# A change to a kernel

A Trainium2 kernel in Tile. Each change is traced through the code before it is run; then its result is given, and at the end why.

## The inputs

From the reference program:

~~~python
D_MODEL = 1024
BATCH = 1
SEQ = 512
DEPTH = 2
D_NSA = 512
D_LRU = 512
D_CONV = 512
D_MIX = D_NSA + D_LRU + D_CONV
HEAD_DIM = 64
N_HEADS = D_NSA // HEAD_DIM
N_KV = 2
N_REP = N_HEADS // N_KV
KV_W = N_KV * HEAD_DIM
L_CMP = 32
S_CMP = 16
CMP_HIDDEN = 256
L_SLC = 64
K_SEL = 16
WINDOW = 512
Q_BLOCK = 128
N_BRANCH = 3
ROPE_THETA = 10000.0
LRU_BLOCKS = 8
LRU_BLOCK_W = D_LRU // LRU_BLOCKS
LRU_CONV = 4
LRU_C = 8.0
CONV_K = 31
EPS = 1e-6
NEG = -1e30
FORCE = 1e4
COL_SIZES = (D_NSA, KV_W, KV_W, KV_W, KV_W, KV_W, KV_W, N_HEADS * N_BRANCH,
             D_NSA, D_LRU, D_LRU, D_CONV, D_CONV, D_CONV)
N_IN = D_NSA * 2 + KV_W * 6 + N_HEADS * N_BRANCH + D_LRU * 2 + D_CONV * 3
kernel_name = "hybrid_nsa_rglru_conformer_parallel"
_drawn_inputs = setup_inputs
def setup_inputs(seed: int = 0) -> dict:
    key = jax.random.key(seed)
    ks = jax.random.split(key, 24)
    f32 = jnp.float32
    nrm = lambda k, shape, s: jax.random.normal(k, shape, f32) * s
    u = jax.random.uniform(ks[13], (DEPTH, D_LRU), f32, 0.9, 0.999)
    sg = u ** (1.0 / LRU_C)
    lam = jnp.log(sg / (1.0 - sg))
    return {
        "x": jax.random.normal(ks[0], (BATCH, SEQ, D_MODEL), f32),
        "positions": jnp.broadcast_to(jnp.arange(SEQ, dtype=jnp.int32), (BATCH, SEQ)),
        "norm_g": 1.0 + nrm(ks[1], (DEPTH, D_MODEL), 0.02),
        "w_in": nrm(ks[2], (DEPTH, D_MODEL, N_IN), D_MODEL ** -0.5),
        "b_gate": nrm(ks[3], (DEPTH, N_HEADS * N_BRANCH), 0.02),
        "cmp_pos": nrm(ks[4], (DEPTH, 2, L_CMP, HEAD_DIM), 0.02),
        "cmp_w1": nrm(ks[5], (DEPTH, 2, L_CMP * HEAD_DIM, CMP_HIDDEN), (L_CMP * HEAD_DIM) ** -0.5),
        "cmp_w2": nrm(ks[6], (DEPTH, 2, CMP_HIDDEN, HEAD_DIM), CMP_HIDDEN ** -0.5),
        "lru_conv_w": nrm(ks[7], (DEPTH, LRU_CONV, D_LRU), LRU_CONV ** -0.5),
        "lru_conv_b": nrm(ks[8], (DEPTH, D_LRU), 0.02),
        "lru_w_a": nrm(ks[9], (DEPTH, LRU_BLOCKS, LRU_BLOCK_W, LRU_BLOCK_W), LRU_BLOCK_W ** -0.5),
        "lru_b_a": nrm(ks[10], (DEPTH, D_LRU), 0.02),
        "lru_w_i": nrm(ks[11], (DEPTH, LRU_BLOCKS, LRU_BLOCK_W, LRU_BLOCK_W), LRU_BLOCK_W ** -0.5),
        "lru_b_i": nrm(ks[12], (DEPTH, D_LRU), 0.02),
        "lru_lam": lam,
        "conv_dw_w": nrm(ks[14], (DEPTH, CONV_K, D_CONV), CONV_K ** -0.5),
        "conv_dw_b": nrm(ks[15], (DEPTH, D_CONV), 0.02),
        "conv_ln_g": 1.0 + nrm(ks[16], (DEPTH, D_CONV), 0.02),
        "conv_ln_b": nrm(ks[17], (DEPTH, D_CONV), 0.02),
        "conv_w_pw2": nrm(ks[18], (DEPTH, D_CONV, D_CONV), D_CONV ** -0.5),
        "w_out": nrm(ks[19], (DEPTH, D_MIX, D_MODEL), D_MIX ** -0.5),
        "final_g": 1.0 + nrm(ks[20], (D_MODEL,), 0.02),
    }
def setup_inputs(seed=0):
    import zlib
    import numpy as np
    out = dict(_drawn_inputs(seed))
    spreads = {}
    factors = {'norm_g': 4.4,
     'b_gate': 8.0,
     'cmp_pos': 8.0,
     'lru_b_a': 22.215,
     'lru_b_i': 8.0,
     'conv_dw_b': 4.775,
     'conv_ln_g': 8.0,
     'conv_ln_b': 8.0,
     'final_g': 8.762}
    for name, (base, spread) in spreads.items():
        noise = np.random.default_rng([zlib.crc32(name.encode()), seed]).standard_normal(out[name].shape)
        drawn = base * np.exp(spread * noise) if base else spread * noise
        out[name] = __import__('jax').numpy.asarray(drawn.astype(out[name].dtype))
    for name, factor in factors.items():
        out[name] = (out[name] * factor).astype(out[name].dtype)
    return out
~~~

## The kernel

This version passes the check below. Parts that the changes do not touch are left out, as marked.

~~~python
from contextlib import ExitStack
from types import SimpleNamespace
import concourse.bass as bass
import concourse.tile as tile
from concourse import mybir
from concourse._compat import with_exitstack
F32 = mybir.dt.float32
F32R = mybir.dt.float32r
BF16 = mybir.dt.bfloat16
I32 = mybir.dt.int32
AF = mybir.ActivationFunctionType
OP = mybir.AluOpType
AX = mybir.AxisListType
T = 512
DM = 1024
DEPTH = 2
NIN = 4376
EPS = 1e-6
BIG = 1e30
COL = dict(q=0, k_c=512, v_c=640, k_s=768, v_s=896, k_w=1024, v_w=1152, z_nsa=1304, u_lru=1816, z_lru=2328,
           glu_a=2840, glu_b=3352, z_conv=3864)
TWO_PI = 6.283185307179586
def split_two_pi():
    import numpy as np
    parts, rest = [], TWO_PI
    for _ in range(3):
        m = np.float32(rest)
        bits = np.array([m], np.float32).view(np.uint32) & np.uint32(0xFFFFF000)
        p = float(bits.view(np.float32)[0])
        parts.append(p)
        rest -= p
    return parts
LAST_ROWS = "s10 c s00 r30 s01 r20 d r10 t00 o0 t01 s11 v00 v01 r21 L N2 t10 W t11 r31 N3 o1 v10 v11 T2 r11 N1 r01 " \
            "T3 r00 N0 V2 T1 V3 T0 V1 V0"
START = "q3 c3 e3 p30 p31 q2 c2 w0 e2 t30 p20 t31 q1 p21 c1 w1 e1 t20 p10 t21 q0 p11 c0 w2 e0 t10 p00 t11 p01 t00 t01"
@with_exitstack
def tile_hybrid_trunk(ctx, tc, x_in, positions, norm_g, w_in, b_gate, cmp_pos, cmp_w1, cmp_w2, lru_conv_w,
                      lru_conv_b, lru_w_a, lru_b_a, lru_w_i, lru_b_i, lru_lam, conv_dw_w, conv_dw_b, conv_ln_g,
                      conv_ln_b, conv_w_pw2, w_out, final_g, inv_freq, out):
    nc = tc.nc
    ctx.enter_context(nc.allow_non_contiguous_dma(reason="small parameter vectors"))
    V, S, G, PE, SP = nc.vector, nc.scalar, nc.gpsimd, nc.tensor, nc.sync
    const = ctx.enter_context(tc.tile_pool(name="const", bufs=1))
    main = ctx.enter_context(tc.tile_pool(name="main", bufs=1))
    wpool = ctx.enter_context(tc.tile_pool(name="wpool", bufs=2))
    work = ctx.enter_context(tc.tile_pool(name="work", bufs=2))
    psum = ctx.enter_context(tc.tile_pool(name="psum", bufs=2, space=bass.MemoryType.PSUM))
    TAGS = dict(h=4, p=10, P=4, t=16)
    def big(name, dt=F32, tag="t"):
        return main.tile([128, 512], dt, name=name, tag=tag, bufs=TAGS[tag])
    def pair(name, dt=F32):
        return main.tile([128, 2, 512], dt, name=name, tag="p", bufs=TAGS["p"])
    def quad(name):
        return main.tile([128, 4, 512], F32R, name=name, tag="h", bufs=TAGS["h"])
    ident = const.tile([128, 128], F32, name="ident")
    identb = const.tile([128, 128], BF16, name="identb")
    zeros, one = (lambda z: (z[:, :192], z[0:1, 384:]))(big("zeros"))
    ones = const.tile([128, 1], F32, name="ones")
    mask = const.tile([128, 512], BF16, name="mask")
    maskb = mask[:, 384:]
    cmask = const.tile([128, 4, 32], BF16, name="cmask")
    seen = const.tile([128, 1], F32, name="seen")
# ... lines 63 to 65 left out
    power = const.tile([128, 1], F32, name="power")
# ... lines 67 to 76 left out
    fold = const.tile([124, 2, 32], F32, name="fold")
# ... lines 78 to 82 left out
    vcz = const.tile([128, 2, 2, 64], F32R, name="vcz")
    G.memset(vcz.bitcast(F32), 0.0)
    saved = [tc.dram_tile([128, 2, 512], F32, name=f"xs{t}") for t in range(4)]
    def load_x(l, X, order):
        for t in order:
            X[t] = pair(f"x{t}")
            SP.dma_start(out=X[t], in_=saved[t] if l else x_in[0, t * 128:(t + 1) * 128, :].rearrange(
                "p (a c) -> p a c", a=2))
        return X
    ctab = const.tile([128, 512], F32, name="ctab")
    stab = const.tile([128, 512], F32, name="stab")
    def rope_tables():
        c1, c2, c3 = split_two_pi()
        inv = const.tile([128, 2], F32, name="inv")
        SP.dma_start(out=inv, in_=inv_freq)
        pi = big("pi", I32)
        SP.dma_start(out=pi, in_=bass.AP(tensor=positions.tensor, offset=positions.offset, ap=[[0, 128], [1, 512]]))
        ang = big("ang")
        V.tensor_copy(ang, pi)
        V.tensor_scalar(ang, ang, inv[:, 0:1], None, op0=OP.mult)
        ki = big("ki", I32)
        V.tensor_scalar(ki, ang, 1.0 / TWO_PI, None, op0=OP.mult)
        kf = big("kf")
        V.tensor_copy(kf, ki)
        khi = big("khi", I32)
        V.tensor_scalar(khi, ki, 12, 12, op0=OP.arith_shift_right, op1=OP.arith_shift_left)
        kh = big("kh")
        V.tensor_copy(kh, khi)
        kl = big("kl")
        V.tensor_tensor(kl, kf, kh, op=OP.subtract)
        for c in (c1, c2, c3):
            for k in (kh, kl):
                V.scalar_tensor_tensor(ang, k, -c, ang, op0=OP.mult, op1=OP.add)
        V.tensor_scalar(ang, ang, 3.1415925, -3.1415925, op0=OP.min, op1=OP.max)
        S.activation(stab, ang, AF.Sin)
        V.tensor_scalar(stab, stab, inv[:, 1:2], None, op0=OP.mult)
        S.activation(ctab, ang, AF.Sin, scale=0.5)
        V.tensor_tensor(ctab, ctab, ctab, op=OP.mult)
        V.tensor_scalar(ctab, ctab, -2.0, 1.0, op0=OP.mult, op1=OP.add)
    def cast(out, in_):
        S.copy(out, in_)
    def lower(out, in_, hi, eng=None):
        (eng or V).tensor_tensor(out, in_, hi.bitcast(F32), op=OP.subtract)
    def raw_tile():
        return wpool.tile([128, 2048], F32, name="raw", tag="raw", bufs=2)
    def w_cols(l, *cols, rows=(0, 8)):
        k0, nk = rows
        n = sum(c[1] for c in cols)
        r = raw_tile()[:, :nk * n].rearrange("p (k c) -> p k c", k=nk)
        o = 0
        for c, m in cols:
            SP.dma_start(out=r[:, :, o:o + m],
                         in_=w_in[l, k0 * 128:(k0 + nk) * 128, c:c + m].rearrange("(k p) c -> p k c", p=128))
            o += m
        return r
    def w_tiles(l, name):
        for a in range(2):
            r = w_cols(l, (COL[name] + a * 256, 256))
            for i in range(2):
                yield w_pair(r, i * 128)
    def w_split(src, into=None):
        if into:
            hi, lo = into
        else:
            hi = wpool.tile([128, 1024], F32R, name="whi", tag="whi", bufs=3)
            lo = wpool.tile([128, 1024], F32R, name="wlo", tag="wlo", bufs=3)
            hi, lo = (w.rearrange("p (k c) -> p k c", k=src.shape[1]) for w in (hi, lo))
        cast(hi, src)
        lower(lo, src, hi)
        return hi, lo
    def w_pair(r, c0):
        parts = w_split(r[:, :, c0:c0 + 128])
        return [[part[:, k, :] for k in range(8)] for part in parts]
    turn = [0]
    def acc(wide=False):
        turn[0] += 1
        if wide and turn[0] % 2:
            return psum.tile([128, 512], F32, name="acc", tag="ps", bufs=3)
        return psum.tile([128, 512], F32, name="acc", tag="acc", bufs=2)
    def proj(Hh, Hl, w):
        p = acc(True)
        hi, lo = w
        n = 0
        for k in range(8):
            for w, h in ((hi, Hh), (hi, Hl), (lo, Hh)):
                PE.matmul(p, w[k], h[k], start=n == 0, stop=n == 23)
                n += 1
        return p
    def root_seed(y, v4):
        s = work.tile([128, 2], F32, name="nw", tag="nw", bufs=4)
        G.tensor_tensor(y, v4, power, op=OP.pow)
        V.tensor_scalar(s[:, 0:1], v4, -1.0, None, op0=OP.mult)
        return s
    def root_step(y, s):
        V.scalar_tensor_tensor(s[:, 1:2], y, s[:, 0:1], y, op0=OP.mult, op1=OP.mult)
        V.scalar_tensor_tensor(y, s[:, 1:2], 3.0, y, op0=OP.add, op1=OP.mult)
    def rsqrt(y, v4):
        root_step(y, root_seed(y, v4))
    def rms_norm(x, gb, name, last=False):
        y = pair(name)
        ss = work.tile([128, 4], F32, name="ss", tag="ss", bufs=4)
# ... lines 184 to 196 left out
    def load_g(ap):
        g = pair("g")
        SP.dma_start(out=g, in_=bass.AP(tensor=ap.tensor, offset=ap.offset, ap=[[0, 128], [512, 2], [1, 512]]))
        return g
    def opening(l, X):
# ... lines 202 to 204 left out
        WV, wv, hs, ss, sd = [None] * 8, [], {}, {}, {}
        def load_wv(*rows):
            wv.append(w_cols(l, (COL["v_s"], 128), (COL["v_w"], 152), rows=rows))
        def load_bg():
            o.bg = work.tile([128, 24], F32, name="bg", tag="bg", bufs=1)
            SP.dma_start(out=o.bg, in_=bass.AP(tensor=b_gate.tensor, offset=b_gate[l].offset, ap=[[0, 128], [1, 24]]))
        def loads():
            load_wv(0, 6)
            load_wv(6, 2)
            o.gb = load_g(norm_g[l])
            load_bg()
        def turned(t, n):
            p = psum.tile([128, 4, 128], F32, name="pt", tag="tr", bufs=2)
            for k in range(4):
                PE.transpose(p[:, k, :], hs[t][:, n, k * 128:(k + 1) * 128], ident)
            sl = slice(t * 128, (t + 1) * 128)
            o.last = [S.copy(H2[0][n][:, :, sl], p),
                      V.tensor_tensor(H2[1][n][:, :, sl], p, H2[0][n][:, :, sl].bitcast(F32), op=OP.subtract)]
        def value_weights(j):
            n = 3 if j < 2 else 2
            src = wv[j][:, :n] if len(wv) == 3 else wv[j // 2][:, 3 * j % 6:3 * j % 6 + n, :]
            hi, lo = (main.tile([128, 4 if j == 2 else 2, 512], F32R, name="wv",
                                tag=(f"kh{j}", f"kl{j}")[w] if j < 2 else f"qs{w}", bufs=1) for w in range(2))
            hi, lo = (w.rearrange("p a b -> p (a b)")[:, :n * 280].rearrange("p (k c) -> p k c", k=n) for w in (hi, lo))
            cast(hi, src)
            lower(lo, src, hi)
            WV[3 * j:3 * j + n] = [(hi[:, k], lo[:, k]) for k in range(n)]
        def norm(t):
            SP.dma_start(out=saved[t], in_=X[t])
            hs[t] = rms_norm(X[t], o.gb, "hnat", t == 0)
        def values(t):
            p = acc()
            sl = slice(t * 128, (t + 1) * 128)
            m = 0
            for k in range(8):
                for w, h in ((WV[k][0], o.Hh), (WV[k][0], o.Hl), (WV[k][1], o.Hh)):
                    PE.matmul(p[:, 0:280], h[k][:, sl], w, start=m == 0, stop=m == 23)
                    m += 1
            v = main.tile([128, 4, 2, 64], F32R, name="vv", tag="vv", bufs=4)
            pv = p[:, 0:256].rearrange("p (b d) -> p b d", b=4)
            S.copy(v[:, :, 0, :], pv)
            V.tensor_tensor(v[:, :, 1, :], pv, v[:, :, 0, :].bitcast(F32), op=OP.subtract)
            o.VV[t] = v
            gt = main.tile([128, 24], F32, name="gt", tag="gt", bufs=4)
            V.tensor_tensor(gt, p[:, 256:280], o.bg, op=OP.add)
            S.activation(gt, gt, AF.Tanh, scale=0.5)
            V.tensor_scalar(gt, gt, 0.5, 0.5, op0=OP.mult, op1=OP.add)
            o.GT[t] = gt
        def turned_tile(t):
            for n in range(2):
                turned(t, n)
        def weights():
            for j in range(3):
                value_weights(j)
# ... lines 259 to 270 left out
        gp = [psum.tile([128, 512], F32, name="acc", tag="ps", bufs=3) for n in range(2)]
        for n in range(2):
            PE.matmul(gp[n], one, grow[:, n * 512:(n + 1) * 512], start=True, stop=True)
        def squares(t):
            hs[t] = pair("hnat")
            ss[t] = work.tile([128, 4], F32, name="ss", tag="ss", bufs=4)
            S.activation(hs[t], X[t], AF.Square, accum_out=ss[t][:, 0:1])
        def seed(t):
            V.tensor_scalar(ss[t][:, 3:4], ss[t][:, 0:1], 4.0 / DM, 4.0 * EPS, op0=OP.mult, op1=OP.add)
            sd[t] = root_seed(ss[t][:, 2:3], ss[t][:, 3:4])
        def product(t, n):
            V.scalar_tensor_tensor(hs[t][:, n], X[t][:, n], ss[t][:, 2:3], gp[n], op0=OP.mult, op1=OP.mult)
        steps = dict(q=squares, c=seed, e=lambda t: root_step(ss[t][:, 2:3], sd[t]), p=product, t=turned, w=value_weights)
        with tc.manual_schedule(engines={mybir.EngineType.Activation, mybir.EngineType.DVE}):
            for step in START.split():
                steps[step[0]](*map(int, step[1:]))
        for t in (3, 2, 1, 0):
            values(t)
        return o
    def layer(l, X, o):
        Hh, Hl, VV, GT = o.Hh, o.Hl, o.VV, o.GT
        def chan(name, src2d, n):
            t = main.tile([128, 4, n], F32, name=name, tag=name, bufs=1)
            nat = big("nat")
            SP.dma_start(out=nat[:n], in_=src2d)
            p = psum.tile([128, 4, 32], F32, name="pt", tag="tr", bufs=2)
            for ct in range(4):
                PE.transpose(p[:, ct, :n], nat[:n, ct * 128:(ct + 1) * 128], ident[:n, :n])
            V.tensor_copy(t, p[:, :, :n])
            return t
        dww = chan("dww", conv_dw_w[l], 31)
        V.tensor_scalar(dww, dww, 0.5, None, op0=OP.mult)
        prm = main.tile([128, 4, 16], F32, name="prm", tag="prm", bufs=1)
        nat = big("nat")
        for i, a in enumerate((conv_dw_b, conv_ln_g, conv_ln_b, lru_conv_b, lru_b_a, lru_b_i, lru_lam)):
            SP.dma_start(out=nat[i:i + 1], in_=a[l:l + 1, :])
        SP.dma_start(out=nat[7:11], in_=lru_conv_w[l])
        pp = psum.tile([128, 4, 32], F32, name="pt", tag="tr", bufs=2)
        for ct in range(4):
            PE.transpose(pp[:, ct, :11], nat[:11, ct * 128:(ct + 1) * 128], ident[:11, :11])
        V.tensor_copy(prm[:, :, :11], pp[:, :, :11])
        DWB, LNG, LNB, LCB, LBA, LBI, LAM, LCW, CA, CN, HBA, HBI = 0, 1, 2, 3, 4, 5, 6, 7, 11, 12, 13, 14
        sp = work.tile([128, 4, 6], F32, name="sp", tag="sp", bufs=1)
        lam = prm[:, :, LAM]
        V.tensor_scalar(sp[:, :, 0], lam, -1.0, None, op0=OP.mult)
        V.tensor_tensor(sp[:, :, 1], lam, sp[:, :, 0], op=OP.min)
        S.activation(sp[:, :, 1], sp[:, :, 1], AF.Exp)
        V.tensor_scalar(sp[:, :, 2], sp[:, :, 1], 2.0, None, op0=OP.add)
        V.reciprocal(sp[:, :, 2], sp[:, :, 2])
        V.tensor_tensor(sp[:, :, 1], sp[:, :, 1], sp[:, :, 2], op=OP.mult)
        V.tensor_tensor(sp[:, :, 2], sp[:, :, 1], sp[:, :, 1], op=OP.mult)
        V.tensor_scalar(sp[:, :, 3], sp[:, :, 2], 1.0 / 17, None, op0=OP.mult)
        for c in (15, 13, 11, 9, 7, 5, 3):
            V.scalar_tensor_tensor(sp[:, :, 3], sp[:, :, 3], 1.0 / c, sp[:, :, 2], op0=OP.add, op1=OP.mult)
        V.scalar_tensor_tensor(sp[:, :, 3], sp[:, :, 3], 1.0, sp[:, :, 1], op0=OP.add, op1=OP.mult)
        V.tensor_scalar(sp[:, :, 4], sp[:, :, 0], 0.0, None, op0=OP.max)
        V.scalar_tensor_tensor(sp[:, :, 5], sp[:, :, 3], 2.0, sp[:, :, 4], op0=OP.mult, op1=OP.add)
        V.tensor_scalar(prm[:, :, CA], sp[:, :, 5], -4.0, None, op0=OP.mult)
        V.tensor_scalar(prm[:, :, CN], sp[:, :, 5], 4.0, None, op0=OP.mult)
        SG, CONV, KV, KH, KL, XC, R, IG, HL, QS, ZN, ML32, ZC, NT, SW, ML, MC = ([] for _ in range(17))
        MN = {}
        wab = []
        def conv_taps(ct, taps):
            u, a = CONV[ct]
            for j in taps:
                s = 30 - j
                V.scalar_tensor_tensor(a[:, s:], u[:, :T - s], dww[:, ct, j:j + 1], a[:, s:], op0=OP.mult, op1=OP.add)
        def halves(p, u, us, scale):
            S.activation(u, p, AF.Copy, scale=scale)
            for b in range(4):
                c = b ^ 1
                S.copy(us[b * 32:b * 32 + 32], u[c * 32:c * 32 + 32])
            V.tensor_tensor(u, u, ctab, op=OP.mult)
        def rope_pair(r, scale):
            u, us = pair("ru"), pair("rs")
            for i in range(2):
                halves(proj(Hh, Hl, w_pair(r, i * 128)), u[:, i], us[:, i], scale)
            V.tensor_tensor(us, us, stab.unsqueeze(1).to_broadcast([128, 2, 512]), op=OP.mult)
            V.tensor_tensor(u, u, us, op=OP.add)
            return u, us
        def split_pair(u, us):
            cast(us.bitcast(F32R), u)
            V.tensor_tensor(u.bitcast(F32R), u, us, op=OP.subtract)
            return us, u
        def out_weights(kt0, n, pairs=False):
            r = raw_tile().rearrange("p (k c) -> p k c", k=4)
            SP.dma_start(out=r, in_=w_out[l, kt0 * 128:(kt0 + 4) * 128, n * 512:(n + 1) * 512]
                         .rearrange("(k p) c -> p k c", p=128))
            W = []
            for k in (0, 2):
                hi, lo = w_split(r[:, k:k + 2], [pair("ow", F32R) for _ in range(2)] if pairs and k else None)
                W += [(hi[:, i], lo[:, i]) for i in range(2)]
            return W
        def out_rows(X, t, n, W, M):
            p = acc()
            mh, ml = M
            m = 0
            for k in range(4):
                for w, h in ((W[k][0], mh), (W[k][0], ml), (W[k][1], mh)):
                    PE.matmul(p, h[:, k], w, start=m == 0, stop=m == 11)
                    m += 1
            V.tensor_tensor(X[t][:, n], X[t][:, n], p, op=OP.add)
        def out_proj(X, kt0, M):
            for n in range(2):
                W = out_weights(kt0, n)
                for t in (3, 2, 1, 0):
                    out_rows(X, t, n, W, [m[:, :, t * 128:(t + 1) * 128] for m in M])
        KC = main.tile([128, 2, 2, 32], F32R, name="kc", tag="kc", bufs=1)
        KCH, KCL = KC[:, 0], KC[:, 1]
        def do_glu():
            wb, wa = w_tiles(l, "glu_b"), w_tiles(l, "glu_a")
            for c0 in range(0, 4, 2):
                for ct in (c0, c0 + 1):
                    p = proj(Hh, Hl, next(wb))
                    sg = big(f"sg{ct}")
                    S.activation(sg, p, AF.Tanh, scale=0.5)
                    SG.append(sg)
                for ct in (c0, c0 + 1):
                    p = proj(Hh, Hl, next(wa))
                    u = SG[ct]
                    V.scalar_tensor_tensor(u, u, 1.0, p, op0=OP.add, op1=OP.mult)
                    a = big(f"cv{ct}")
                    S.activation(a, u, AF.Identity, scale=dww[:, ct, 30:31], bias=prm[:, ct, DWB:DWB + 1])
                    CONV.append((u, a))
        KR, QR = [], []
        def do_k():
            KR.append(rope_pair(w_cols(l, (COL["k_s"], 128), (COL["k_w"], 128)), 1.0))
        def do_ks():
            hi, lo = split_pair(*KR[0])
            KH[:] = [main.tile([128, 2, 512], F32R, name=f"KH{g}", tag=f"kh{g}", bufs=1) for g in range(2)]
            KL[:] = [main.tile([128, 2, 512], F32R, name=f"KL{g}", tag=f"kl{g}", bufs=1) for g in range(2)]
            for g in range(2):
                for o in range(2):
                    SP.dma_start(out=KH[g][o * 64:o * 64 + 64].bitcast(F32), in_=hi[g * 64:g * 64 + 64])
                    SP.dma_start(out=KL[g][o * 64:o * 64 + 64].bitcast(F32), in_=lo[g * 64:g * 64 + 64])
        def do_kv():
            r = w_cols(l, (COL["k_c"], 256))
            for c in range(2):
# ... lines 409 to 411 left out
                if c == 0:
# ... lines 413 to 415 left out
                    V.tensor_tensor(dv, *(x.rearrange("p (m s) -> p m s", s=2) for x in (u, us)), op=OP.add)
                else:
                    S.copy(dv, p.rearrange("p (m s) -> p m s", s=2))
                KV.append(d)
        def do_lru_w():
            wab[:] = [big(f"wab{i}").rearrange("p (c j) -> p c j", c=4) for i in range(2)]
            for i, w in enumerate((lru_w_a, lru_w_i)):
                G.memset(wab[i], 0.0)
                for s in range(2):
                    SP.dma_start(out=wab[i][s * 64:s * 64 + 64, :, s * 64:s * 64 + 64],
                                 in_=w[l].rearrange("(c s) i j -> s i c j", s=2)[s])
        def u_lru(ct, w):
            p = proj(Hh, Hl, w)
            u = big("lu")
            S.copy(u, p)
            xc = big(f"xc{ct}")
            S.activation(xc, p, AF.Identity, scale=prm[:, ct, LCW + 3:LCW + 4], bias=prm[:, ct, LCB:LCB + 1])
            for j in range(3):
                s = 3 - j
                V.scalar_tensor_tensor(xc[:, s:], u[:, :T - s], prm[:, ct, LCW + j:LCW + j + 1], xc[:, s:],
                                       op0=OP.mult, op1=OP.add)
            XC.append(xc)
        def do_q():
            QS[:] = [main.tile([128, 4, 512], F32R, name=f"QS{o}", tag=f"qs{o}", bufs=1) for o in range(2)]
            for a in range(2):
                QR.append(rope_pair(w_cols(l, (COL["q"] + a * 256, 256)), -0.125))
        def do_qs(a):
            hi, lo = split_pair(*QR[a])
            for o in range(2):
                for part, half in ((hi, o), (lo, 1 - o)):
                    SP.dma_start(out=QS[o][half * 64:half * 64 + 64, a * 2:a * 2 + 2].bitcast(F32),
                                 in_=part[o * 64:o * 64 + 64])
        RP, GP = [], []
        def gate(ct):
            if ct == 0:
                V.tensor_scalar(prm[:, :, HBA:HBA + 2], prm[:, :, LBA:LBA + 2], 0.5, None, op0=OP.mult)
            if ct % 2 == 0:
                RP.append(pair("rr"))
                GP.append(pair("rg"))
            r, ig = RP[-1][:, ct % 2], GP[-1][:, ct % 2]
            p = acc()
            PE.matmul(p, wab[0][:, ct, :], XC[ct], start=True, stop=True)
            S.activation(r, p, AF.Tanh, scale=0.5, bias=prm[:, ct, HBA:HBA + 1])
            p = acc()
            PE.matmul(p, wab[1][:, ct, :], XC[ct], start=True, stop=True)
            S.activation(ig, p, AF.Tanh, scale=0.5, bias=prm[:, ct, HBI:HBI + 1])
            V.scalar_tensor_tensor(ig, ig, 1.0, XC[ct], op0=OP.add, op1=OP.mult)
# ... lines 463 to 466 left out
            V.scalar_tensor_tensor(r, sq, 1.0, r, op0=OP.add, op1=OP.mult)
            R.append(r)
            IG.append(ig)
        def do_scan():
            for ct in range(4):
                V.scalar_tensor_tensor(IG[ct], IG[ct], 0.5, R[ct], op0=OP.mult, op1=OP.mult)
                V.tensor_tensor_scan(XC[ct], XC[ct], IG[ct], 0.0, op0=OP.mult, op1=OP.add)
                HL.append(XC[ct])
        def z_nsa():
            for ct, w in enumerate(w_tiles(l, "z_nsa")):
                p = proj(Hh, Hl, w)
                if ct % 2 == 0:
                    ZN.append(pair("zn"))
                z = ZN[-1][:, ct % 2]
                S.activation(z, p, AF.Tanh, scale=0.5)
                V.scalar_tensor_tensor(z, z, 1.0, p, op0=OP.add, op1=OP.mult)
                yield
        def do_u_lru():
            for ct, w in enumerate(w_tiles(l, "u_lru")):
                u_lru(ct, w)
                if ct >= 2:
                    gate(ct - 2)
            for ct in range(4 - 2, 4):
                gate(ct)
            with tc.manual_schedule(engines={mybir.EngineType.Activation}):
                for rp in RP:
                    S.activation(rp, rp, AF.Sqrt)
        def z_lru():
            for ct, w in enumerate(w_tiles(l, "z_lru")):
                p = proj(Hh, Hl, w)
                z = big("z")
                S.activation(z, p, AF.Tanh, scale=0.5)
                V.scalar_tensor_tensor(z, z, 1.0, p, op0=OP.add, op1=OP.mult)
                V.scalar_tensor_tensor(HL[ct], z, 0.5, HL[ct], op0=OP.mult, op1=OP.mult)
                ML32.append(HL[ct])
                yield
        def do_z_conv():
            for ct, w in enumerate(w_tiles(l, "z_conv")):
                p = proj(Hh, Hl, w)
                z = big("zc")
                S.activation(z, p, AF.Tanh, scale=0.5)
                V.scalar_tensor_tensor(z, z, 1.0, p, op0=OP.add, op1=OP.mult)
                ZC.append(z)
        CMP = {}
        def do_prep(c):
            pos = work.tile([16, 128], F32, name="pos", tag="oe", bufs=1)
            SP.dma_start(out=pos, in_=cmp_pos[l, c].rearrange("(j s) d -> j (s d)", s=2))
            pt = psum.tile([128, 16], F32, name="pt", tag="tr", bufs=2)
            PE.transpose(pt, pos, ident[:16, :16])
            posT = work.tile([128, 16], F32, name="posT", tag="posT", bufs=1)
# ... lines 517 to 522 left out
            for hf in range(2):
# ... lines 524 to 528 left out
                M = pair("cMs", F32R).rearrange("p a b -> p (a b)")[:, :992].rearrange("p (j n) -> p j n", j=8)
# ... lines 530 to 532 left out
        def do_main(c, between):
# ... lines 534 to 536 left out
            ph = psum.tile([128, 256], F32, name="pt", tag="tr", bufs=2)
            for hf in range(2):
# ... lines 539 to 542 left out
                M = CMP[c, hf]
                for a in range(2):
                    hi, lo = w_split(r[:, 4 * a:4 * a + 4, :])
                    for k in range(4):
                        j = 4 * a + k
                        for w in (hi, lo):
                            PE.matmul(ph[:124], M[:, j], w[:, k], start=hf == 0 and j == 0 and w is hi,
                                      stop=hf == 1 and j == 7 and w is lo)
            hs = big("hs")[:124, :256]
            S.copy(hs, ph[:124])
            ph = psum.tile([128, 2, 64], F32, name="pt", tag="tr", bufs=2)
            for a in range(2):
                PE.matmul(ph[:, a], hs[:, a * 128:a * 128 + 128], fold.rearrange("p g n -> p (g n)"), start=True,
                          stop=True)
            hid = work.tile([128, 2, 64], F32, name="hid", tag="m")
            S.activation(hid, ph, AF.Tanh, scale=0.5)
            V.scalar_tensor_tensor(hid, hid, 1.0, ph, op0=OP.add, op1=OP.mult)
            if c == 0:
                pk = psum.tile([128, 2, 32], F32, name="pt", tag="tr", bufs=2)
                for a in range(2):
                    PE.matmul(pk.rearrange("p g n -> p (g n)"), w2[:, a].rearrange("p o d -> p (o d)"), hid[:, a, :],
                              start=a == 0, stop=a == 1)
                S.activation(KCH, pk, AF.Copy, scale=0.5)
                V.scalar_tensor_tensor(KCL, pk, 0.5, KCH.bitcast(F32), op0=OP.mult, op1=OP.subtract)
            else:
                pk = psum.tile([64, 64], F32, name="pt", tag="tr", bufs=2)
                for a in range(2):
                    PE.matmul(pk, hid[:, a, :], w2[:, a, 0, :], start=a == 0, stop=a == 1)
                for g in range(2):
                    b = slice(g * 32, g * 32 + 32)
# ... lines 573 to 576 left out
        def do_conv():
            for ct in range(4):
                conv_taps(ct, range(30))
        def do_ml():
            ML[:] = [quad("mlh"), quad("mll")]
            for ct in range(4):
                cast(ML[0][:, ct], ML32[ct])
                lower(ML[1][:, ct], ML32[ct], ML[0][:, ct])
        def do_ln():
            for t in range(4):
                p = psum.tile([128, 512], F32, name="pt", tag="tr", bufs=2)
                for ct in range(4):
                    PE.transpose(p[:, ct * 128:(ct + 1) * 128], CONV[ct][1][:, t * 128:(t + 1) * 128], ident)
                st = work.tile([128, 6], F32, name="st", tag="st")
                mv = work.tile([128, 4], F32, name="mv", tag="mv")
                V.bn_stats(st, p)
                V.bn_aggr(mv[:, 0:2], st)
                V.tensor_scalar(mv[:, 1:2], mv[:, 1:2], 4.0, 4.0 * EPS, op0=OP.mult, op1=OP.add)
                rsqrt(mv[:, 2:3], mv[:, 1:2])
                nt = big("nt")
                V.scalar_tensor_tensor(mv[:, 3:4], mv[:, 0:1], -1.0, mv[:, 2:3], op0=OP.mult, op1=OP.mult)
                S.activation(nt, p, AF.Identity, scale=mv[:, 2:3], bias=mv[:, 3:4])
                NT.append(nt)
            SWP = [[pair(f"sw{w}", F32R) for _ in range(2)] for w in range(2)]
            SW[:] = [[SWP[w][ct // 2][:, ct % 2] for w in range(2)] for ct in range(4)]
            for ct in range(4):
                p = psum.tile([128, 512], F32, name="pt", tag="tr", bufs=2)
                for t in range(4):
                    PE.transpose(p[:, t * 128:(t + 1) * 128], NT[t][:, ct * 128:(ct + 1) * 128], ident)
                y = big("y")
                s = big("s")
                S.activation(y, p, AF.Identity, scale=prm[:, ct, LNG:LNG + 1], bias=prm[:, ct, LNB:LNB + 1])
                S.activation(s, y, AF.Tanh, scale=0.5)
                V.scalar_tensor_tensor(s, s, 1.0, y, op0=OP.add, op1=OP.mult)
                cast(SW[ct][0], s)
                lower(SW[ct][1], s, SW[ct][0])
        def do_pw2():
            MC[:] = [quad("mch"), quad("mcl")]
            pw = None
            for ct in range(4):
                if ct % 2 == 0:
                    pw = [None] * 4
                    for a in range(2):
                        pwa = big("pwr").rearrange("p (k c) -> p k c", k=2)
                        SP.dma_start(out=pwa, in_=conv_w_pw2[l, a * 256:(a + 1) * 256, ct * 128:ct * 128 + 256]
                                     .rearrange("(k p) c -> p k c", p=128))
                        hi, lo = w_split(pwa, [big("pw", F32R).rearrange("p (k c) -> p k c", k=2) for _ in range(2)])
                        for k in range(2):
                            pw[a * 2 + k] = (hi[:, k], lo[:, k])
                p = acc()
                cs = slice((ct % 2) * 128, (ct % 2) * 128 + 128)
                m = 0
                for k in range(4):
                    for w, h in ((pw[k][0], SW[k][0]), (pw[k][0], SW[k][1]), (pw[k][1], SW[k][0])):
                        PE.matmul(p, w[:, cs], h, start=m == 0, stop=m == 11)
                        m += 1
                V.scalar_tensor_tensor(ZC[ct], ZC[ct], 0.25, p, op0=OP.mult, op1=OP.mult)
                cast(MC[0][:, ct], ZC[ct])
                lower(MC[1][:, ct], ZC[ct], MC[0][:, ct])
        def do_attn():
            GA = [GT[i].rearrange("p (h b) -> p h b", b=3) for i in range(4)]
            def compressed_weights(i):
                gates = GA[i]
                qs = slice(i * 128, (i + 1) * 128)
                pc = psum.tile([128, 4, 2, 2, 32], F32, name="pt", tag="tr", bufs=2)
                for h in range(8):
                    r, g = h % 4, h // 4
                    PE.matmul(pc[:, r, g], QS[h % 2][:, h // 2, qs], KC[:, :, g, :], start=h == 0, stop=False)
                pc = pc.rearrange("p r g w n -> p (r g) w n")
                PE.matmul(pc[:, :, 0, :], identb, cmask[:, i, :].unsqueeze(1).to_broadcast([128, 8, 32]), start=False,
                          stop=True)
                cs = work.tile([128, 8, 32], F32, name="cs", tag="cp")
                S.copy(cs, pc[:, :, 1, :])
                V.tensor_tensor(cs, pc[:, :, 0, :], cs, op=OP.add)
                sm = work.tile([128, 3, 8], F32, name="sm", tag="sm", bufs=4)
                V.tensor_reduce(sm[:, 0, :], cs, axis=AX.X, op=OP.min)
                cp = work.tile([128, 8, 32], F32, name="cp", tag="cp")
                G.tensor_tensor(cs, cs, sm[:, 0, :].unsqueeze(2).to_broadcast([128, 8, 32]), op=OP.subtract)
                S.activation(cp, cs, AF.Exp, scale=-1.0)
                V.tensor_reduce(sm[:, 1, :], cp, axis=AX.X, op=OP.add)
                V.reciprocal(sm[:, 2, :], sm[:, 1, :])
                rg = sm[:, 2, :].rearrange("p (r g) -> p r g", g=2)
                V.tensor_tensor(rg, rg, gates[:, :, 0].rearrange("p (g r) -> p r g", g=2), op=OP.mult)
                if i == 0:
                    V.tensor_scalar(sm[:, 2, :], sm[:, 2, :], seen, None, op0=OP.mult)
                V.tensor_tensor(cp, cp, sm[:, 2, :].unsqueeze(2).to_broadcast([128, 8, 32]), op=OP.mult)
                return cp
            def turned_compressed(cp):
                pt = psum.tile([128, 2, 128], F32, name="pt", tag="tr", bufs=2)
                for a in range(2):
                    PE.transpose(pt[:, a, :], cp[:, 4 * a:4 * a + 4, :].rearrange("p h n -> p (h n)"), ident)
                CT = big("ct", F32R).rearrange("p (a s q) -> p a s q", a=2, s=2)
                ch = work.tile([128, 2, 128], F32R, name="ch", tag="m")
                dn, up = slice(0, 64), slice(64, 128)
                S.copy(CT[dn, :, 0], pt[dn])
                S.copy(ch[up], pt[up])
                S.copy(CT[dn, :, 1], pt[up])
                V.tensor_tensor(CT[up, :, 0], pt[dn], CT[dn, :, 0].bitcast(F32), op=OP.subtract)
                V.tensor_tensor(CT[up, :, 1], pt[up], ch[up].bitcast(F32), op=OP.subtract)
                return CT
            def weights_of(i, h0, nh, b):
                L, g = (i + 1) * 128, h0 // 4
                qs = slice(i * 128, (i + 1) * 128)
                ps = psum.tile([128, 512], F32, name="ps", tag="ps", bufs=3)
                sc = ps[:, :nh * L].rearrange("p (r k) -> p r k", r=nh)
                for r in range(nh):
                    q = QS[(h0 + r) % 2][:, (h0 + r) // 2, qs]
                    PE.matmul(sc[:, r, :], q, KH[g][:, b, :L], start=r == 0, stop=False)
                    PE.matmul(sc[:, r, :], q, KL[g][:, b, :L], start=False, stop=i > 0 and r == nh - 1)
                hm = work.tile([128, 3, 4], F32, name="hm", tag="hm", bufs=8)
                P = big("P", tag="P")
                if i == 0:
                    PE.matmul(sc, identb, maskb.unsqueeze(1).to_broadcast([128, nh, 128]), start=False, stop=True)
                    V.tensor_reduce(hm[:, 0, :nh], sc, axis=AX.X, op=OP.min)
                for r in range(nh):
                    p = P[:, r * L:(r + 1) * L]
                    if i:
                        V.tensor_tensor_reduce(p, sc[:, r, :], mask[:, 512 - L:], 1.0, BIG, OP.add, OP.min,
                                               hm[:, 0, r:r + 1])
                    S.activation(p, p if i else sc[:, r, :], AF.Exp, scale=-1.0, bias=hm[:, 0, r:r + 1],
                                 accum_out=hm[:, 1, r:r + 1])
                V.reciprocal(hm[:, 2, :nh], hm[:, 1, :nh])
                for r in range(nh):
                    G.tensor_scalar(P[:, r * L:(r + 1) * L], P[:, r * L:(r + 1) * L], hm[:, 2, r:r + 1],
                                    GA[i][:, h0 + r, 1 + b:2 + b], op0=OP.mult, op1=OP.mult)
                return P
            def turned_weights(i, P, nh, dst):
                pt = psum.tile([128, 4, 128], F32, name="pt", tag="tr", bufs=2)
                for kb in range(nh * (i + 1)):
                    PE.transpose(pt[:, kb, :], P[:, kb * 128:(kb + 1) * 128], ident)
                src = pt[:, :nh * (i + 1), :].rearrange("p (r k) q -> p k r q", r=nh)
                S.copy(dst[0], src)
                V.tensor_tensor(dst[1], src, dst[0].bitcast(F32), op=OP.subtract)
            def new_po(g, CT):
                po = psum.tile([128, 512], F32, name="po", tag="po", bufs=1)
                PE.matmul(po, vcz[:, g].rearrange("p o d -> p (o d)"), CT.rearrange("p a s q -> p (a s q)"),
                          start=True, stop=False)
                return po
            def values(po, i, g, b, PT, last):
                for kb in range(i + 1):
                    v = VV[kb][:, 2 * b + g].rearrange("p o d -> p (o d)")
                    for w in range(2):
                        PE.matmul(po, v, PT[w][:, kb].rearrange("p r q -> p (r q)"), start=False,
                                  stop=last and kb == i and w == 1)
            def merged(po, i, g):
                qs = slice(i * 128, (i + 1) * 128)
                po4 = po.rearrange("p (a s q) -> p a s q", a=2, s=2)
                oe = work.tile([128, 2, 128], F32, name="oe", tag="oe", bufs=1)
                m = work.tile([128, 2, 128], F32, name="m", tag="m")
                for s in range(2):
                    mine, other = (slice(x * 64, x * 64 + 64) for x in (s, 1 - s))
                    S.copy(oe[mine], po4[other, :, s, :])
                    V.tensor_tensor(m[mine], po4[mine, :, s, :], oe[mine], op=OP.add)
                V.scalar_tensor_tensor(m, m, 0.5, ZN[g][:, :, qs], op0=OP.mult, op1=OP.mult)
                mh, ml = [w[:, 2 * g:2 * g + 2, :] for w in MN[i]]
                S.copy(mh, m)
                V.tensor_tensor(ml, m, mh.bitcast(F32), op=OP.subtract)
            for i in range(4):
                MN[i] = [None, None]
            def new_mn(i):
                MN[i][:] = [big(f"mn{w}", F32R).rearrange("p (k q) -> p k q", k=4) for w in range(2)]
            for i in (2, 3, 1):
                CT = turned_compressed(compressed_weights(i))
                new_mn(i)
                nh = {1: 2, 2: 1, 3: 1}[i]
                for g in range(2):
                    po = new_po(g, CT)
                    for v0 in range(0, 4, 2):
                        for b in range(2):
                            PT = [pair("pt", F32R).rearrange("p a (k r q) -> p (a k) r q", k=2, r=2) for _ in range(2)]
                            for r0 in range(0, 2, nh):
                                P = weights_of(i, 4 * g + v0 + r0, nh, b)
                                turned_weights(i, P, nh, [PT[w][:, :i + 1, r0:r0 + nh, :] for w in range(2)])
                            values(po[:, v0 * 128:(v0 + 2) * 128], i, g, b, PT, v0 == 2 and b == 1)
                    merged(po, i, g)
            def last_rows(X):
                new_mn(0)
                nxt = opening(l + 1, X) if l + 1 < DEPTH else None
                with tc.manual_schedule(engines={mybir.EngineType.PE}):
                    W, PTS, Ps, PO = {}, {}, {}, {}
                    def soft(g, b):
                        Ps[g, b] = weights_of(0, 4 * g, 4, b)
                    def turn(g, b):
                        PTS[g, b] = [big("pt", F32R).rearrange("p (k r q) -> p k r q", k=1, r=4) for _ in range(2)]
                        turned_weights(0, Ps[g, b], 4, PTS[g, b])
                    def comp():
                        PO["c"] = compressed_weights(0)
                    def turn_comp():
                        PO["c"] = turned_compressed(PO["c"])
                    def open_po(g):
                        PO[g] = new_po(g, PO["c"])
                    def vals(g, b):
                        values(PO[g], 0, g, b, PTS[g, b], b == 1)
                        if b == 1:
                            merged(PO[g], 0, g)
                    def rows(t, n):
                        if n not in W:
                            W[n] = out_weights(0, n, n == 1)
                        out_rows(X, t, n, W[n], MN[t])
                    steps = dict(s=soft, t=turn, c=comp, d=turn_comp, o=open_po, v=vals, r=rows)
                    if nxt:
                        steps |= nxt.steps
                    for step in LAST_ROWS.split():
                        if step[0] in steps:
                            steps[step[0]](*map(int, step[1:]))
                return nxt
            return last_rows
        if l == 0:
            rope_tables()
        do_glu()
        do_q()
        do_kv()
        do_lru_w()
        do_qs(0)
        do_k()
        do_qs(1)
        do_prep(0)
        do_ks()
        do_u_lru()
        do_prep(1)
        do_main(0, z_nsa())
        do_scan()
        do_main(1, z_lru())
        do_ml()
        do_conv()
        X = load_x(l, [None] * 4, range(4))
        do_z_conv()
        do_ln()
        out_proj(X, 4, ML)
        do_pw2()
        last_rows = do_attn()
        out_proj(X, 8, MC)
        return X, last_rows(X)
    X = [None] * 4
    o = opening(0, X)
    for l in range(DEPTH):
        X, o = layer(l, X, o)
    gb = load_g(final_g)
    for t in (2, 3, 1, 0):
        o = rms_norm(X[t], gb, "o", t == 0)
        for c in ((0, 1), (1, 2)) if t == 0 else ((0, 2),):
            SP.dma_start(out=out[0, t * 128:(t + 1) * 128, c[0] * 512:c[1] * 512].rearrange("p (a c) -> p a c", c=512),
                         in_=o[:, c[0]:c[1]])
_INS = ["x", "positions", "norm_g", "w_in", "b_gate", "cmp_pos", "cmp_w1", "cmp_w2", "lru_conv_w", "lru_conv_b",
        "lru_w_a", "lru_b_a", "lru_w_i", "lru_b_i", "lru_lam", "conv_dw_w", "conv_dw_b", "conv_ln_g", "conv_ln_b",
        "conv_w_pw2", "w_out", "final_g"]
def kernel(**inputs):
    import numpy as np
    import concourse.bacc as bacc
    from concourse.bass_utils import run_bass_kernel_spmd
    nc = bacc.Bacc("TRN2", target_bir_lowering=False, num_devices=1)
    arrays, args = {}, []
    for name in _INS:
        a = np.ascontiguousarray(inputs[name])
        arrays[f"in_{name}_dram"] = a
        args.append(nc.dram_tensor(f"in_{name}_dram", a.shape, mybir.dt.from_np(a.dtype), kind="ExternalInput").ap())
    freq = (10000.0 ** (-np.arange(0, 64, 2, dtype=np.float64) / 64)).astype(np.float32)
    sign = np.repeat(np.array([-1, 1, -1, 1], np.float32), 32)
    arrays["inv_freq_dram"] = np.stack([np.tile(freq, 4), sign], axis=1).copy()
    args.append(nc.dram_tensor("inv_freq_dram", (128, 2), F32, kind="ExternalInput").ap())
    args.append(nc.dram_tensor("out_0_dram", (1, T, DM), F32, kind="ExternalOutput").ap())
    with tile.TileContext(nc) as tc:
        tile_hybrid_trunk(tc, *args)
    r = run_bass_kernel_spmd(nc, [arrays], core_ids=[0])
    return r.results[0]["out_0_dram"]
~~~

## The check

Each version is built for the chip and then run in the instruction-level simulator with its race detector on. The run must end, and the outputs must be finite and agree with the reference within bounds. A version can fail by a data race, a semaphore race, a deadlock, NaN or inf, wrong values, a read of memory that it has not written, or a refusal by the build. The simulator fills memory that was never written with NaN and refuses most reads of bytes that still belong to an earlier tile. Tile gives a tile its slot at its first write; tiles of one tag take their slots in the order in which the code first writes them, while other ready work may be reordered; a deadlock over slots is found when the kernel is built.

## Change 1, to the kernel above

~~~diff
--- before.py
+++ after.py
@@ -1,4 +1,5 @@
 from contextlib import ExitStack
+from itertools import chain
 from types import SimpleNamespace
 import concourse.bass as bass
 import concourse.tile as tile
@@ -30,8 +31,10 @@
         parts.append(p)
         rest -= p
     return parts
-LAST_ROWS = "s10 c s00 r30 s01 r20 d r10 t00 o0 t01 s11 v00 v01 r21 L N2 t10 W t11 r31 N3 o1 v10 v11 T2 r11 N1 r01 " \
-            "T3 r00 N0 V2 T1 V3 T0 V1 V0"
+ROWS = "r20 r30 L r21 N2 W r31 N3 r10"
+AHEAD = 3
+FILL = {2: 2.5, 3: 2.5, 1: 5, 0: 9}
+LAST = "T2 r11 N1 v T3 r01 r00 N0 V2 T1 V3 T0 V1 V0"
 START = "q3 c3 e3 p30 p31 q2 c2 w0 e2 t30 p20 t31 q1 p21 c1 w1 e1 t20 p10 t21 q0 p11 c0 w2 e0 t10 p00 t11 p01 t00 t01"
 @with_exitstack
 def tile_hybrid_trunk(ctx, tc, x_in, positions, norm_g, w_in, b_gate, cmp_pos, cmp_w1, cmp_w2, lru_conv_w,
@@ -369,12 +372,15 @@
                 for w, h in ((W[k][0], mh), (W[k][0], ml), (W[k][1], mh)):
                     PE.matmul(p, h[:, k], w, start=m == 0, stop=m == 11)
                     m += 1
+                    if m < 12:
+                        yield
             V.tensor_tensor(X[t][:, n], X[t][:, n], p, op=OP.add)
+            yield
         def out_proj(X, kt0, M):
             for n in range(2):
                 W = out_weights(kt0, n)
                 for t in (3, 2, 1, 0):
-                    out_rows(X, t, n, W, [m[:, :, t * 128:(t + 1) * 128] for m in M])
+                    yield from out_rows(X, t, n, W, [m[:, :, t * 128:(t + 1) * 128] for m in M])
         KC = main.tile([128, 2, 2, 32], F32R, name="kc", tag="kc", bufs=1)
         KCH, KCL = KC[:, 0], KC[:, 1]
         def do_glu():
@@ -633,7 +639,8 @@
                 V.scalar_tensor_tensor(ZC[ct], ZC[ct], 0.25, p, op0=OP.mult, op1=OP.mult)
                 cast(MC[0][:, ct], ZC[ct])
                 lower(MC[1][:, ct], ZC[ct], MC[0][:, ct])
-        def do_attn():
+                yield
+        def do_attn(X):
             GA = [GT[i].rearrange("p (h b) -> p h b", b=3) for i in range(4)]
             def compressed_weights(i):
                 gates = GA[i]
@@ -735,52 +742,77 @@
                 MN[i] = [None, None]
             def new_mn(i):
                 MN[i][:] = [big(f"mn{w}", F32R).rearrange("p (k q) -> p k q", k=4) for w in range(2)]
-            for i in (2, 3, 1):
-                CT = turned_compressed(compressed_weights(i))
-                new_mn(i)
-                nh = {1: 2, 2: 1, 3: 1}[i]
-                for g in range(2):
-                    po = new_po(g, CT)
-                    for v0 in range(0, 4, 2):
-                        for b in range(2):
-                            PT = [pair("pt", F32R).rearrange("p a (k r q) -> p (a k) r q", k=2, r=2) for _ in range(2)]
-                            for r0 in range(0, 2, nh):
-                                P = weights_of(i, 4 * g + v0 + r0, nh, b)
-                                turned_weights(i, P, nh, [PT[w][:, :i + 1, r0:r0 + nh, :] for w in range(2)])
-                            values(po[:, v0 * 128:(v0 + 2) * 128], i, g, b, PT, v0 == 2 and b == 1)
-                    merged(po, i, g)
-            def last_rows(X):
-                new_mn(0)
-                nxt = opening(l + 1, X) if l + 1 < DEPTH else None
-                with tc.manual_schedule(engines={mybir.EngineType.PE}):
-                    W, PTS, Ps, PO = {}, {}, {}, {}
-                    def soft(g, b):
-                        Ps[g, b] = weights_of(0, 4 * g, 4, b)
-                    def turn(g, b):
-                        PTS[g, b] = [big("pt", F32R).rearrange("p (k r q) -> p k r q", k=1, r=4) for _ in range(2)]
-                        turned_weights(0, Ps[g, b], 4, PTS[g, b])
-                    def comp():
-                        PO["c"] = compressed_weights(0)
-                    def turn_comp():
-                        PO["c"] = turned_compressed(PO["c"])
-                    def open_po(g):
-                        PO[g] = new_po(g, PO["c"])
-                    def vals(g, b):
-                        values(PO[g], 0, g, b, PTS[g, b], b == 1)
-                        if b == 1:
-                            merged(PO[g], 0, g)
-                    def rows(t, n):
-                        if n not in W:
-                            W[n] = out_weights(0, n, n == 1)
-                        out_rows(X, t, n, W[n], MN[t])
-                    steps = dict(s=soft, t=turn, c=comp, d=turn_comp, o=open_po, v=vals, r=rows)
-                    if nxt:
-                        steps |= nxt.steps
-                    for step in LAST_ROWS.split():
-                        if step[0] in steps:
-                            steps[step[0]](*map(int, step[1:]))
-                return nxt
-            return last_rows
+            nh = {0: 4, 1: 2, 2: 1, 3: 1}
+            Ps, PTS, CP, CT, PO, W, waiting = {}, {}, {}, {}, {}, {}, []
+            nxt = opening(l + 1, X) if l + 1 < DEPTH else None
+            def soft(i, g, v0, b, r0):
+                Ps[i, g, v0, b, r0] = weights_of(i, 4 * g + v0 + r0, nh[i], b)
+            def turn(i, g, v0, b, r0):
+                if r0 == 0:
+                    if i == 0:
+                        PTS[i, g, v0, b] = [big("pt", F32R).rearrange("p (k r q) -> p k r q", k=1, r=4)
+                                            for _ in range(2)]
+                    else:
+                        PTS[i, g, v0, b] = [pair("pt", F32R).rearrange("p a (k r q) -> p (a k) r q", k=2, r=2)
+                                            for _ in range(2)]
+                    waiting.append((i, g, v0, b))
+                PT = PTS[i, g, v0, b]
+                turned_weights(i, Ps[i, g, v0, b, r0], nh[i], [w[:, :i + 1, r0:r0 + nh[i], :] for w in PT])
+            def vals():
+                i, g, v0, b = waiting.pop(0)
+                n = max(nh[i], 2)
+                if v0 == b == 0:
+                    PO[g] = new_po(g, CT[i])
+                last = v0 + n == 4 and b == 1
+                values(PO[g][:, v0 * 128:(v0 + n) * 128], i, g, b, PTS[i, g, v0, b], last)
+                if last:
+                    merged(PO[g], i, g)
+            def rows(t, n):
+                if n not in W:
+                    W[n] = out_weights(0, n, n == 1)
+                return out_rows(X, t, n, W[n], MN[t])
+            def steps(work):
+                for step in work.split():
+                    if step == "v":
+                        vals()
+                    elif step[0] == "r":
+                        yield from rows(*map(int, step[1:]))
+                    elif nxt:
+                        nxt.steps[step[0]](*map(int, step[1:]))
+            U = [(i, g, v0, b, r0) for i in (2, 3, 1, 0) for g in range(2) for v0 in range(0, 4, max(nh[i], 2))
+                 for b in range(2) for r0 in range(0, max(nh[i], 2), nh[i])]
+            begin = {i: [u[0] for u in U].index(i) for i in range(4)}
+            with tc.manual_schedule(engines={mybir.EngineType.PE}):
+                pw2 = do_pw2()
+                CP[2] = compressed_weights(2)
+                for k in range(AHEAD):
+                    soft(*U[k])
+                    next(pw2)
+                CT[2] = turned_compressed(CP[2])
+                for _ in pw2:
+                    pass
+                new_mn(2)
+                filling = chain(out_proj(X, 8, MC), steps(ROWS))
+                due = 0
+                for k, u in enumerate(U):
+                    if k + AHEAD < len(U):
+                        soft(*U[k + AHEAD])
+                    for i in (3, 1, 0):
+                        if k == begin[i] - 6:
+                            CP[i] = compressed_weights(i)
+                        if k == begin[i] - 3:
+                            CT[i] = turned_compressed(CP[i])
+                            new_mn(i)
+                    turn(*u)
+                    due += FILL[u[0]]
+                    while due >= 1:
+                        next(filling, None)
+                        due -= 1
+                    if u[4] + nh[u[0]] >= 2 and len(waiting) > 1:
+                        vals()
+                for _ in chain(filling, steps(LAST)):
+                    pass
+            return nxt
         if l == 0:
             rope_tables()
         do_glu()
@@ -802,11 +834,9 @@
         X = load_x(l, [None] * 4, range(4))
         do_z_conv()
         do_ln()
-        out_proj(X, 4, ML)
-        do_pw2()
-        last_rows = do_attn()
-        out_proj(X, 8, MC)
-        return X, last_rows(X)
+        for _ in out_proj(X, 4, ML):
+            pass
+        return X, do_attn(X)
     X = [None] * 4
     o = opening(0, X)
     for l in range(DEPTH):
~~~

### Trace

1. Hunks in order.
 - Import of `chain`; `LAST_ROWS` gives way to `ROWS`, `AHEAD = 3`, `FILL` and `LAST`.
 - `out_rows` and `out_proj` become generators (tag "acc", X tiles, `W`).
 - `do_pw2` yields after each `ct` (tags "t", "h", "acc"; reads SW pairs).
 - `do_attn(X)`: one software pipeline over units `U`, all under `manual_schedule` on PE (tags "P", "p", "t", "ps", "acc", "tr", "po"); `opening(l + 1, X)` is called earlier; `new_mn` and PT tiles are first written at other points.
 - Layer tail: `out_proj(X, 4, ML)` is drained, then `do_attn(X)` is returned.

2. The unit list. For i=2 and i=3, `nh` is 1, so 2·2·2·2 = 16 units each: k=0..15 and k=16..31. For i=1, `nh` is 2: 8 units, k=32..39. For i=0, `nh` is 4 and `max(nh[i], 2)` is 4: 4 units, k=40..43. So `begin` = {2:0, 3:16, 1:32, 0:40}. Compressed weights are issued at k=10, 26 and 34, turned at k=13, 29 and 37. Each `CT[i]` is set before its `new_po` in `vals`.

3. Yields. `out_rows` yields for m=1..11 plus once after the add: 12 per call, the first 11 each following a matmul and the twelfth following the last matmul and the add. `out_proj(X, 8, MC)` gives 8·12 = 96. `ROWS` holds five r steps, 60 more; total 156. `FILL` spends 16·2.5 + 16·2.5 + 8·5 + 4·9 = 156. `MC` is passed as a list object that `MC[:] =` has filled before the generator's first trip, and `for _ in pw2` has drained it.

4. Are MN tiles written before the r steps read them? Call 97 opens r20. By k=34, 95 calls are spent, so r20 opens at k=35. Call 109 opens r30 at k=37. `vals` for the last i=3 group is popped at k=32, when the first i=1 group joins `waiting`, so `merged(po, 3, 1)` precedes r30. Call 145 opens r10 at k=42; the last i=1 group is popped at k=40. In `LAST`, `v` precedes r01 and r00. All four reads are covered.

5. P tiles: `TAGS` gives P=4. `soft(*U[k + AHEAD])` at trip k needs a fourth tile beside units k, k+1 and k+2; the slot comes from unit k−1, whose transposes stand earlier in PE order. That count fits: three ahead plus one.

6. Value-weight tiles reuse tags `kh`, `kl`, `qs`. `W` runs at call 133, in trip k=41 (calls 130–138). The last `soft`, U[43], is issued at k=40 and compressed weights for i=0 at k=34, so every reader of KH, KL and QS is earlier. No reader is left behind.

7. Tag "raw", bufs=2. `L` takes both slots, then r21 asks for a raw tile in `out_weights(0, 1, True)`, while the casts that free the first one are written later, in `W`. Is that a cycle? Those casts run on ACT and DVE, which this block does not pin, and their destinations wait only for the soft matmuls, which precede r21 on PE. The casts can be taken before r21, so this place by itself does not close a cycle.

8. Tag "p", bufs=10, early trips. Residents throughout: X, four pairs from `load_x`; `ZN`, two pairs, read by `merged` until i=0. During `do_pw2`, SWP adds four: 10, released when pw2 is drained. In the unit loop, a PT group is two pairs, and `waiting` keeps one earlier group while the new one is written: 6 + 4 = 10. At k=2, `turn` for the second group makes `waiting` two long; `vals` is called at k=3, after its r0=1 turn, and frees the first. A third group is first written at k=4. The count is full but closes.

9. Tag "p" at the change from i=1 to i=0. At k=39 `waiting` holds (1,1,2,0) and (1,1,2,1); `vals` pops the first. Two PT pairs stay live. At k=40 the order of the loop body is `soft(*U[43])`, `turn(*U[40])` with PT from `big` (tag "t"), then the fill, and only then `vals()` for (1,1,2,1).

10. The fill at k=40 makes calls 121 to 129. Call 121 resumes r30, ends it, runs `L` and enters r21. In `L` (`loads`), `o.gb = load_g(norm_g[l])` writes a pair g. The norms read it, and N2 stands after r21 in `ROWS`, with N0 near the end of `LAST`. Then r21 meets `n not in W` for n=1 and calls `out_weights(0, 1, True)`, which at k=2 takes `[pair("ow", F32R) for _ in range(2)]`. The mapping of steps L and N lies in omitted lines of `opening`; the printed `loads`, `norm` and the step letters agree with this reading.

11. Total of pairs at that point: X 4, ZN 2, PT of (1,1,2,1) 2, g 1, ow 2. That is 11 against `p=10`. In the old code, the attention loop for i=1 was written ahead of this point, so the sum was 9 with ow, and 10 with one `hnat`.

12. Can any holder leave before the eleventh is needed? The ow pairs are written hi first (`cast`), then lo (`lower`), after g, so the lo pair is the one without a slot.
 - PT (1,1,2,1) leaves after `values`, the PE matmuls of `vals()` at the end of k=40.
 - ZN leaves after `merged(PO[0 or 1], 0, g)`, later.
 - g leaves after N0, later.
 - X tiles are still accumulated into by r21, r31 and the rest.
 - ow hi waits for r01, its last reader.

13. Does PE need lo before that `vals`? Calls 121 to 129 issue r21 matmuls 0 to 8. Matmuls 6 and 7 use `W[2][0]`, which is ow hi; matmul 8 uses `W[2][1]`, which is ow lo. Call 129 is in k=40's fill, ahead of `vals()`. With `manual_schedule(engines={mybir.EngineType.PE})` that order is fixed: matmul 8 waits for lo, lo waits for a pair slot, the only slot that could come free waits for the `values` matmuls, and those stand behind matmul 8 on PE. This is a closed cycle. Reordering on DVE or ACT does not help, since the missing event is on PE.

14. Layer scope. The cycle needs `nxt`, so it occurs in layer 0, where `l + 1 < DEPTH`. In layer 1 `L` is skipped and the sum is 4 + 2 + 2 + 2 = 10, which fits.

15. Remaining places. PSUM tags are unchanged at 3 + 2 + 2 + 1 = 8 banks. Interleaved groups lie in different tiles (acc, ps, po, tr), so no `first_mm` clears another group's bits, by the Trainium skill's PSUM page, where clearing covers one bank. New VV and GT tiles come after `v`, the last reader of the old ones.

16. Weighing. The slot cycle on tag "p" is met in every schedule that keeps PE order, and it is found while slots are assigned. The raw-tag order in step 7 is possible but not needed for the failure. The forecast is that the build will report a deadlock over the pair slots.

Verdict before the run: it deadlocks (chance of passing: 5 in 100).

### Result

The version deadlocked.

~~~text
DeadlockException: Deadlock detected!
Tile raw_4206 (needed by I-4207, InstDMACopy from kernel.py::137) is waiting for a slot of tag 'raw' (without tag= or offset=, a tile's tag is its name) of pool 'wpool' (bufs=2); all of that tag's slots are held by raw_3679, raw_4142.
Tile ow_3686 (needed by I-3688, InstTensorTensor from kernel.py::128) is waiting for a slot of tag 'p' of pool 'main' (bufs=10); all of that tag's slots are held by g_3675, ow_3685, pt_3619, pt_3620, x0_1864, x1_1866, x2_1868, x3_1870, zn_1354, zn_1445.
Tile whi_4144 (needed by I-4146, InstTensorCopy from kernel.py::126) is waiting for a slot of tag 'whi' (without tag= or offset=, a tile's tag is its name) of pool 'wpool' (bufs=3); all of that tag's slots are held by whi_3443, whi_3447, whi_3681.
If the tiles on a line above must be live at the same time, raise bufs= for their tag or give some of them another tag.
  line 868, in kernel: with tile.TileContext(nc) as tc:
~~~

## Trying a fix

Steps 11 to 13 found this: ow_3686 is the low output weight, and pt_3619 and pt_3620 among the ten holders of tag 'p' are the last i=1 group. A repair must put that group's `vals()` before the fill on PE; bufs need not grow.

~~~diff
--- before.py
+++ after.py
@@ -805,10 +805,10 @@
                             new_mn(i)
                     turn(*u)
+                    if u[4] + nh[u[0]] >= 2 and len(waiting) > 1:
+                        vals()
                     due += FILL[u[0]]
                     while due >= 1:
                         next(filling, None)
                         due -= 1
-                    if u[4] + nh[u[0]] >= 2 and len(waiting) > 1:
-                        vals()
                 for _ in chain(filling, steps(LAST)):
                     pass
~~~

At k=40 the last i=1 values now precede call 121, so r21 meets X 4, ZN 2, g 1 and ow 2: nine pairs. N2 likely adds one `hnat`, which makes ten and fits; its X tile then leaves before N3. MN tiles are merged no later than before. The raw and whi lines are downstream waits of the next layer. The remaining risk is a pair taken in omitted lines or a later fault that the first hid. Chance of passing: 86 in 100.

The patched version passed the check.

The run confirms that `vals()` before the fill ends the deadlock, in the simulator's check; the patched version was not run on a chip. It cures the fault and keeps every part of the change. The try says that a repair must put that `vals()` before the fill, which is too strict: keeping the fill as it was but having `L` and `r21` open behind that `vals()` on PE would break the same cycle. The swap holds in every trip of both layers, though only k=40 of layer 0 needed it, so the fill no longer stands between a group's last transposes and the values of the group before. The reading of the next norms as one `hnat` each rests on left-out lines.

## Why change 1 failed

By the stated check, a tile needs a slot at its first write, and tiles of one tag are first written in code order; the code fixes the order on PE. So a wait for a slot must not depend on a matmul that stands behind the reader of the waiting tile. Before the change, the i=1 loop ended with its own `values` and `merged` ahead of `last_rows`, so no pair of that loop had to wait for a matmul written behind `r21`.

On a chip. The build stops while the instructions are being ordered, so no program exists and nothing reaches a chip.

The trace in hindsight. The forecast was right. Steps 10 to 13 decided it. Two side remarks are false and change nothing. Step 11 counts the old code one too high: `LAST_ROWS` has `v01`, whose `merged` is the last reader of the first `zn`, before `r21` and `L`, so the sum there was 8 with `ow` and `g`, and 9 with one `hnat`. Step 15 calls `v` the last reader of the old `GT` tiles, but `GT` is last read in `weights_of`, by the last `soft` at k=40; of the two, `v` reads only `VV`.

The message bears out step 10's reading of `L`: g_3675 is held, so `L` had loaded `g` before `ow`. It also agrees with step 7: raw_3679 had its slot, so a slot taken by the loads of `L` had been released, and that place closed no cycle of its own. Step 12's claim that g lasts to N0 leans on left-out lines of `rms_norm`, but the message shows g still held. The pass of the patched version agrees with step 15 on PSUM and on the new `VV` and `GT` tiles: no fault hid there that the check could see.

To carry over. When steps are re-interleaved under a fixed PE order, add up every live tile of a tag at each new first write, and check whether the matmul that would free a slot stands behind a matmul that needs the waiting tile.
